# A change to a kernel

A Trainium2 kernel in Tile. Each change is traced through the code before it is run; then its result is given, and at the end why.

## The inputs

From the reference program:

~~~python
D_MODEL = 2048
BATCH = 1
SEQ = 256
DEPTH = 1
MIX_WIDTH = D_MODEL
ATTN_HEAD_DIM = 128
ATTN_WIDTH = MIX_WIDTH // 2
ATTN_HEADS = ATTN_WIDTH // ATTN_HEAD_DIM
MOBA_BLOCK = 256
MOBA_TOPK = 3
MOBA_QCHUNK = 32
REL_BUCKETS = 32
REL_MAX_DIST = 128
SSM_WIDTH = MIX_WIDTH - ATTN_WIDTH
SSM_HEAD_DIM = 64
SSM_HEADS = SSM_WIDTH // SSM_HEAD_DIM
SSM_GROUPS = 2
SSM_HEADS_PER_GROUP = SSM_HEADS // SSM_GROUPS
SSM_STATE = 128
SSM_CONV = 4
SSM_CHUNK = 128
SSM_CONV_CH = SSM_WIDTH + 2 * SSM_GROUPS * SSM_STATE
IN_COLS = 3 * ATTN_WIDTH + SSM_WIDTH + SSM_CONV_CH + SSM_HEADS
FFN_HIDDEN = 256 * (-(-8 * D_MODEL // (3 * 256)))
FFN_CONV = 3
NORM_EPS = 1e-6
NEG = -1e30
kernel_name = 'hybrid_moba_ssd_convffn'
_drawn_inputs = setup_inputs
def setup_inputs(seed: int = 0) -> dict:
    key = jax.random.key(seed)
    ks = jax.random.split(key, 18)
    f32 = jnp.float32
    def normal(k, shape, scale):
        return jax.random.normal(k, shape, f32) * scale
    def gain(k, width):
        return 1.0 + normal(k, (DEPTH, width), 0.02)
    x = normal(ks[0], (BATCH, SEQ, D_MODEL), 1.0)
    rel_bias = normal(ks[1], (REL_BUCKETS, ATTN_HEADS), 0.5)
    ln_mix_pre = gain(ks[2], D_MODEL)
    w_in = normal(ks[3], (DEPTH, D_MODEL, IN_COLS), D_MODEL ** -0.5)
    ssm_conv_w = normal(ks[4], (DEPTH, SSM_CONV, SSM_CONV_CH), SSM_CONV ** -0.5)
    ssm_conv_b = normal(ks[5], (DEPTH, SSM_CONV_CH), 0.02)
    dt0 = jnp.exp(jax.random.uniform(ks[6], (DEPTH, SSM_HEADS), f32, math.log(1e-3), math.log(1e-1)))
    dt_bias = dt0 + jnp.log(-jnp.expm1(-dt0))
    a_log = jnp.log(jax.random.uniform(ks[7], (DEPTH, SSM_HEADS), f32, 1.0, 16.0))
    d_skip = 1.0 + normal(ks[8], (DEPTH, SSM_HEADS), 0.1)
    ssm_norm_w = gain(ks[9], SSM_WIDTH)
    w_out = normal(ks[10], (DEPTH, MIX_WIDTH, D_MODEL), MIX_WIDTH ** -0.5)
    ln_mix_post = gain(ks[11], D_MODEL)
    ln_ffn_pre = gain(ks[12], D_MODEL)
    w_ffn_up = normal(ks[13], (DEPTH, D_MODEL, 2 * FFN_HIDDEN), D_MODEL ** -0.5)
    ffn_conv_w = normal(ks[14], (DEPTH, FFN_CONV, 2 * FFN_HIDDEN), FFN_CONV ** -0.5)
    ffn_conv_b = normal(ks[15], (DEPTH, 2 * FFN_HIDDEN), 0.02)
    w_ffn_down = normal(ks[16], (DEPTH, FFN_HIDDEN, D_MODEL), FFN_HIDDEN ** -0.5)
    ln_ffn_post = gain(ks[17], D_MODEL)
    return {'x': x, 'rel_bias': rel_bias, 'ln_mix_pre': ln_mix_pre, 'w_in': w_in,
            'ssm_conv_w': ssm_conv_w, 'ssm_conv_b': ssm_conv_b, 'dt_bias': dt_bias, 'a_log': a_log,
            'd_skip': d_skip, 'ssm_norm_w': ssm_norm_w, 'w_out': w_out, 'ln_mix_post': ln_mix_post,
            'ln_ffn_pre': ln_ffn_pre, 'w_ffn_up': w_ffn_up, 'ffn_conv_w': ffn_conv_w,
            'ffn_conv_b': ffn_conv_b, 'w_ffn_down': w_ffn_down, 'ln_ffn_post': ln_ffn_post}
def setup_inputs(seed=0):
    import zlib
    import numpy as np
    out = dict(_drawn_inputs(seed))
    spreads = {}
    factors = {'ssm_norm_w': 3.671,
     'ln_mix_post': 3.532,
     'ln_ffn_pre': 3.511,
     'ffn_conv_b': 3.477,
     'ln_ffn_post': 4.892}
    for name, (base, spread) in spreads.items():
        noise = np.random.default_rng([zlib.crc32(name.encode()), seed]).standard_normal(out[name].shape)
        drawn = base * np.exp(spread * noise) if base else spread * noise
        out[name] = jnp.asarray(drawn.astype(out[name].dtype))
    for name, factor in factors.items():
        out[name] = (out[name] * factor).astype(out[name].dtype)
    return out
~~~

## The kernel

This version passes the check below. Parts that the changes do not touch are left out, as marked.

~~~python
from contextlib import ExitStack
import numpy as np
import concourse.bass as bass
import concourse.tile as tile
from concourse import mybir
from concourse._compat import with_exitstack
F32 = mybir.dt.float32
F32R = mybir.dt.float32r
I32 = mybir.dt.int32
BF16 = mybir.dt.bfloat16
AF = mybir.ActivationFunctionType
ALU = mybir.AluOpType
AX = mybir.AxisListType
PSUM = bass.MemoryType.PSUM
DRAM = bass.MemoryType.DRAM
P = 128
D = 2048
S = 256
NT = S // P
KT = D // P
H = 8
SH = 16
SG = 2
FF = 5632
NF = FF // P
HALF = NF // 2
EPS = 1e-6
NEG = -1e30
QSCALE = 128.0 ** -0.5
UE = 1024
RELW = 384
RAWB = 4
SPLB = 4
WARM = 16
C3 = 88 + 24
PIECES = [(0, 256, 0), (1664, 2048, 1), (256, 640, 0), (640, 1152, 0), (1152, 1664, 0)]
V_MIXPOST, V_FFNPRE, V_FFNPOST, V_HEADS = 0, D, 2 * D, 3 * D
def f32(ap):
    return ap.bitcast(F32)
class Weights:
    def __init__(self, nc, pool, units):
        self.nc, self.pool, self.units = nc, pool, units
        self.fetched, self.ready, self.place = 0, [], {}
    def split(self, raw, hi, lo, i, s):
        nc = self.nc
        nc.sync.dma_start(out=raw[:, s], in_=self.units[i][:, s])
        nc.scalar.copy(hi[:, s], raw[:, s])
        nc.vector.tensor_tensor(lo[:, s], raw[:, s], f32(hi[:, s]), op=ALU.subtract)
    def tiles(self, i):
        raw = self.pool.tile([P, UE], F32, name="raw", tag="raw", bufs=RAWB)
        if i in self.place:
            hi, lo = self.place[i]
        else:
            hi, lo = (self.pool.tile([P, UE], F32R, name="w" + n, tag="w" + n, bufs=SPLB)
                      for n in ("hi", "lo"))
        self.ready.append((hi, lo))
        return raw, hi, lo, i
    def begin(self, n):
        self.fetched = n
        return [self.tiles(i) for i in range(n)]
    def fetch(self):
        while self.fetched < len(self.units):
            i = self.fetched
            self.fetched += 1
            self.split(*self.tiles(i), slice(0, UE))
            if i not in self.place:
                return
    def take(self):
        while not self.ready:
            self.fetch()
        return self.ready.pop(0)
@with_exitstack
def decoder_layer(ctx, tc, x, xT, win, wdt, wout, wup, wdown, relb, vec, cols, mconv, fconv,
                  consts, onehot, out):
    nc = tc.nc
    ctx.enter_context(nc.allow_non_contiguous_dma(reason="overlapping rows of the bias table"))
    pers = ctx.enter_context(tc.tile_pool(name="pers", bufs=1))
    wp = ctx.enter_context(tc.tile_pool(name="wp", bufs=1))
    acc = ctx.enter_context(tc.tile_pool(name="acc", bufs=4, space=PSUM))
    msc = ctx.enter_context(tc.tile_pool(name="msc", bufs=4, space=PSUM))
    aux = nc.gpsimd.dma_start
    def row_bcast(off, n):
        return bass.AP(tensor=vec.tensor, offset=vec.offset + off, ap=[[0, P], [1, n]])
    def psum(name):
        return msc.tile([P, 512], F32, name=name, tag="m")
    def tok(t):
        return slice(t * P, (t + 1) * P)
    def chunk(c):
        return slice(c * 512, (c + 1) * 512)
    def rsqrt(a, meanwhile=None):
        w = a.shape[-1]
        y, q, r = (pers.tile([P, w], F32, name="rs" + n, tag=f"rs{n}{w}", bufs=4) for n in "yqr")
        nc.gpsimd.tensor_tensor(y, a, mhalf[:, :w], op=ALU.pow)
        if meanwhile:
            meanwhile()
        if w == 1:
            nc.vector.scalar_tensor_tensor(q, y, a, y, op0=ALU.mult, op1=ALU.mult)
        else:
            nc.vector.tensor_tensor(q, y, y, op=ALU.mult)
            nc.vector.tensor_tensor(q, q, a, op=ALU.mult)
        nc.vector.tensor_scalar(q, q, -0.5, 1.5, op0=ALU.mult, op1=ALU.add)
        nc.vector.tensor_tensor(r, y, q, op=ALU.mult)
        return r
    def mean_rsqrt(src, inv):
        w = src.shape[-1]
        a = pers.tile([P, w], F32, name="rsa", tag=f"rsa{w}", bufs=4)
        nc.vector.tensor_scalar(a, src, inv, EPS, op0=ALU.mult, op1=ALU.add)
        return rsqrt(a)
    def early_sum(parts):
        a, b = (pers.tile([P, 1], F32, name="es" + n, tag="es" + n, bufs=2) for n in "ab")
        nc.vector.tensor_reduce(a, parts, axis=AX.X, op=ALU.add)
        nc.vector.tensor_scalar(b, a, 1.0 / D, EPS, op0=ALU.mult, op1=ALU.add)
        return b
    def late_rsqrt(part, early, meanwhile):
        a = pers.tile([P, 1], F32, name="rsa", tag="rsa1", bufs=4)
        nc.vector.tensor_scalar(a, part, 1.0 / D, early, op0=ALU.mult, op1=ALU.add)
        return rsqrt(a, meanwhile)
    def along_tokens(dst, rs):
        ps = psum("prb")
        for t in range(NT):
            nc.tensor.transpose(ps[:, tok(t)], rs[t].to_broadcast([P, P]), ident)
        nc.scalar.copy(dst, ps[:, :S])
    junk = pers.tile([P, 512], F32, name="junk")
    def square_sum(dst, src):
        nc.scalar.activation(junk, src, AF.Square, accum_out=dst)
    def split_evac(dst, k, ts, ps):
        hi, lo = dst[:, k, 0, ts], dst[:, k, 1, ts]
        nc.scalar.copy(hi, ps)
        nc.vector.tensor_tensor(lo, ps, f32(hi), op=ALU.subtract)
    def split_scaled(dst, k, ts, src, w):
        hi, lo = dst[:, k, 0, ts], dst[:, k, 1, ts]
        nc.scalar.activation(hi, src, AF.Copy, scale=w)
        nc.vector.scalar_tensor_tensor(lo, src, w, f32(hi), op0=ALU.mult, op1=ALU.subtract)
    def cols_part(ps, w, aT, k, j):
        s = tok(j)
        nc.tensor.matmul(ps, w[0][:, s], aT[:, k, :, :], start=(k == 0), stop=False)
        end[0] = nc.tensor.matmul(ps[:, :S], w[1][:, s], aT[:, k, 0, :], start=False,
                                  stop=(k == KT - 1)).ins
    def cols_tok(ps, w, aT, k, j, t):
        s = tok(j)
        both = ps.rearrange("p (b c) -> p b c", b=2)[:, :, tok(t)]
        nc.tensor.matmul(both, w[0][:, s], aT[:, k, :, tok(t)], start=(t == 0 and k == 0),
                         stop=False)
        if t == NT - 1:
            nc.tensor.matmul(ps[:, :S], w[1][:, s], aT[:, k, 0, :], start=False,
                             stop=(k == KT - 1))
    def cols_sum(dst, ps):
        nc.scalar.copy(dst, ps[:, S:])
        nc.vector.tensor_tensor(dst, ps[:, :S], dst, op=ALU.add)
    pending, end = [], [None]
    def defer(units, fn, *args):
        pending.append([units, fn, args])
    def tick():
        ws.fetch()
        for p in pending:
            p[0] -= 1
        due = [p for p in pending if p[0] <= 0]
        pending[:] = [p for p in pending if p[0] > 0]
        for _, fn, args in due:
            with tc.issue_after(end[0]):
                fn(*args)
    def cols_tile(ps, aT):
        for u in range(2):
            w = ws.take()
            for j in range(8):
                cols_part(ps, w, aT, u * 8 + j, j)
            tick()
    def cols_first(pss, aT, after):
        for k in range(KT):
            w = ws.take()
            for i, ps in enumerate(pss):
                cols_part(ps, w, aT, k, i)
            tick()
            after(k)
    def cols_pair(pss, aT):
        w = [[ws.take() for _ in pss] for _ in range(2)]
        for t in range(NT):
            for u in range(2):
                for j in range(8):
                    for i, ps in enumerate(pss):
                        cols_tok(ps, w[u][i], aT, u * 8 + j, j, t)
                if t == NT - 1:
                    for _ in pss:
                        tick()
    def col_psum():
        return acc.tile([P, 512], F32, name="pa", tag="a")
    def chunk_psums():
        return [acc.tile([P, 512], F32, name="pa", tag="a") for _ in range(NT)]
    def rows_part(ps, w, aT, k0, t, first, last):
        for j in range(2):
            s = chunk(j)
            a, b = aT[:, k0 + j, 0, tok(t)], aT[:, k0 + j, 1, tok(t)]
            nc.tensor.matmul(ps, a, w[0][:, s], start=(first and j == 0), stop=False)
            nc.tensor.matmul(ps, a, w[1][:, s], start=False, stop=False)
            end[0] = nc.tensor.matmul(ps, b, w[0][:, s], start=False,
                                      stop=(last and j == 1)).ins
    def rows_chunk(pss, aT, kts, first=True, last=True, done=None):
        n = len(kts)
        for i in range(n):
            w = ws.take()
            for t in range(NT):
                rows_part(pss[t], w, aT, kts[i], t, first and i == 0, last and i == n - 1)
            tick()
        if done:
            for t in range(NT):
                done(t, pss[t])
    def rows_staggered(pss, aT, kts, done, late, first=True):
        n = len(kts) - 8
        for i in range(n):
            w = ws.take()
            for t in range(NT):
                rows_part(pss[t], w, aT, kts[i], t, first and i == 0, False)
            tick()
        tail = [ws.take() for _ in range(8)]
        for t, order in ((0, range(8)), (1, (4, 5, 6, 7, 0, 1, 2, 3))):
            for o, j in enumerate(order):
                rows_part(pss[t], tail[j], aT, kts[n + j], t, first and n == 0 and o == 0, o == 7)
                if t == 1:
                    if j >= 4:
                        tick()
                    if o in late:
                        late[o]()
            done(t, pss[t])
    ws = Weights(nc, wp, [win[i] for i in range(win.shape[0])]
                 + [wout[i] for i in range(wout.shape[0])]
                 + [w for half in range(2)
                    for w in [wup[half * 88 + i] for i in range(88)]
                    + [wdown[half * 44 + i] for i in range(44)]])
    cstt = pers.tile([P, 2 * P + SH], F32, name="cst")
    ident, tri = (cstt[:, i * P:(i + 1) * P] for i in range(2))
    fold = cstt[:2 * SH, 2 * P:]
    ones = tri[:, P - 1:P]
    cw = pers.tile([P, 40], F32, name="cw")
    lnm, lnf, nw = cw[:, :KT], cw[:, KT:2 * KT], cw[:, 2 * KT:]
    mhalf = pers.tile([P, 2], F32, name="mhalf")
    nc.vector.memset(mhalf, -0.5)
    warm = pers.tile([P, 2], F32, name="warm")
    nc.scalar.activation(warm, mhalf, AF.Exp)
    rbc = pers.tile([P, S], F32, name="rbc", tag="rbc", bufs=1)
    zero = pers.tile([P, S], BF16, name="zero")
    nc.vector.memset(zero, 0.0)
    idle = psum("idle")
    for _ in range(WARM):
        nc.tensor.matmul(idle[:, :S], zero[:, :P], zero, start=True, stop=True)
    hT = pers.tile([P, KT, 2, S], F32R, name="hT", tag="h", bufs=1)
    with ExitStack() as mctx:
        mx = mctx.enter_context(tc.tile_pool(name="mx", bufs=1))
        mT = mx.tile([P, KT, 2, S], F32R, name="mT")
        with ExitStack() as actx:
            ax = actx.enter_context(tc.tile_pool(name="ax", bufs=1))
            dr = actx.enter_context(tc.tile_pool(name="dr", bufs=1, space=DRAM))
            xr = pers.tile([P, KT, S], F32, name="xr", tag="mm", bufs=1)
            nc.scalar.dma_start(out=cw, in_=cols)
            def load_x(g, n):
                nc.sync.dma_start(out=xr[:, g:g + n, :], in_=xT[:, g:g + n, :])
                for k in range(g, g + n):
                    split_scaled(hT, k, slice(0, S), xr[:, k, :], lnm[:, k:k + 1])
            wdr = ax.tile([P, KT, SH], F32, name="wdr")
            wd = ax.tile([P, KT, 2 * SH], F32R, name="wd")
            hv = ax.tile([P, 3, SH], F32, name="hv")
            mch = ax.tile([P, 12, 5], F32, name="mch")
            rb = ax.tile([33, H], F32, name="rb")
            oh = ax.tile([33, RELW], F32, name="oh", tag="rel", bufs=1)
            xsq = pers.tile([P, NT, D], F32, name="xsq", tag="xt", bufs=1)
            ssx = ax.tile([P, NT], F32, name="ssx")
            def load_small():
                nc.sync.dma_start(out=wdr, in_=wdt)
                nc.scalar.copy(wd[:, :, :SH], wdr)
                nc.vector.tensor_tensor(wd[:, :, SH:], wdr, f32(wd[:, :, :SH]), op=ALU.subtract)
                for dst, src in ((hv, row_bcast(V_HEADS, 48)), (mch, mconv), (cstt, consts),
                                 (rb, relb), (oh, onehot)):
                    nc.sync.dma_start(out=dst, in_=src)
                nc.vector.tensor_scalar(mch, mch, 0.5, None, op0=ALU.mult)
                nc.scalar.activation(aneg, hv[:, 1, :], AF.Exp)
                nc.vector.tensor_scalar(aneg, aneg, -1.0, None, op0=ALU.mult)
            def load_rows(t):
                nc.sync.dma_start(out=xsq[:, t, :], in_=x[0, tok(t), :])
                nc.scalar.activation(xsq[:, t, :], xsq[:, t, :], AF.Square,
                                     accum_out=ssx[:, t:t + 1])
            rr = ax.tile([P, NT], F32, name="rr")
            rh = ax.tile([P, NT], F32, name="rh")
            aneg = ax.tile([P, SH], F32, name="aneg")
            def token_rms():
                nc.vector.tensor_copy(rr, mean_rsqrt(ssx, 1.0 / D))
                nc.vector.tensor_scalar(rh, rr, 0.5, None, op0=ALU.mult)
# ... lines 286 to 295 left out
            def after(k):
                if k % 2 == 0 and k < 10:
                    load_x(6 + k, 2)
                elif k == 5:
                    load_small()
                elif k in (7, 9):
                    load_rows((k - 7) // 2)
                elif k == 13:
                    token_rms()
# ... lines 305 to 311 left out
            dsb = ax.tile([2 * SH, S], F32, name="dsb")
            nc.scalar.copy(dsb, pd)
            def small(name):
                return ax.tile([P, NT, SH], F32, name=name)
            dts, adt, acs, nacs = (small(n) for n in ("dts", "adt", "acs", "nacs"))
            dec, eacs = (ax.tile([P, SH], F32, name=n) for n in ("dec", "eacs"))
            rows = pers.tile([P, NT, SG, 8, P], F32, name="rows", tag="mm", bufs=1)
            acsT = ax.tile([2 * SH, NT, P], F32R, name="acsT")
            foldr = ax.tile([2 * SH, SH], F32R, name="foldr")
# ... lines 321 to 342 left out
            def decays():
                pc = psum("pc").rearrange("p (i c) -> p i c", c=SH)
                for t in range(NT):
                    nc.tensor.matmul(pc[:, t, :], tri, adt[:, t, :], start=True, stop=True)
                nc.tensor.matmul(pc[:, 2, :], ones.to_broadcast([P, P]), adt[:, 0, :], start=True,
                                 stop=True)
                nc.vector.tensor_copy(acs, pc[:, :NT, :])
                nc.vector.tensor_scalar(nacs, acs, -1.0, None, op0=ALU.mult)
                nc.vector.tensor_tensor(dec, pc[:, 2, :], acs[:, 0, :], op=ALU.subtract)
                nc.scalar.activation(dec, dec, AF.Exp)
                nc.scalar.activation(eacs, acs[:, 1, :], AF.Exp)
            def decay_rows():
                both = ax.tile([P, NT, 2, SH], F32R, name="both")
                hi, lo = both[:, :, 0, :], both[:, :, 1, :]
                nc.vector.tensor_copy(hi, acs)
                nc.vector.tensor_tensor(lo, acs, f32(hi), op=ALU.subtract)
                nc.vector.tensor_copy(foldr, fold)
                pat = psum("pat")
                for t in range(NT):
                    nc.tensor.transpose(pat[:2 * SH, tok(t)],
                                        f32(both[:, t, :, :].rearrange("p i h -> p (i h)")), ident)
                nc.vector.tensor_copy(acsT.rearrange("p t c -> p (t c)"), pat[:2 * SH, :S])
            def conv_mix(f, u, dst):
                wv = mch[:, f, :]
                c, th = (ax.tile([P, S], F32, name="cm" + n, tag="cv", bufs=5) for n in "ct")
                nc.vector.tensor_tensor(u, u, rbc, op=ALU.mult)
                nc.scalar.activation(c, u, AF.Identity, scale=wv[:, 3:4], bias=wv[:, 4:5])
                for sh in (1, 2, 3):
                    nc.vector.scalar_tensor_tensor(c[:, sh:], u[:, :S - sh], wv[:, 3 - sh:4 - sh],
                                                   c[:, sh:], op0=ALU.mult, op1=ALU.add)
                nc.scalar.activation(th, c, AF.Tanh)
                nc.vector.scalar_tensor_tensor(dst, th, 1.0, c, op0=ALU.add, op1=ALU.mult)
            bc = ax.tile([P, 4, S], F32, name="bc")
            xs = [ax.tile([P, 1024], F32, name=f"xs{t}") for t in range(NT)]
            btok = ax.tile([P, SG, P], F32, name="btok")
            cbT = ax.tile([P, NT, SG, P], F32, name="cbT")
            def b_and_c():
                pbt = psum("pbt").rearrange("p (g c) -> p g c", c=P)
                for g in range(SG):
                    nc.tensor.transpose(pbt[:, g, :], bc[:, g, :P], ident)
                nc.scalar.copy(btok, pbt[:, :SG, :])
                pcb = psum("pcb").rearrange("p (t g c) -> p t g c", t=NT, g=SG)
                for t in range(NT):
                    for g in range(SG):
                        nc.tensor.matmul(pcb[:, t, g, :], bc[:, g, tok(t)],
                                         bc[:, 2 + g, tok(t)], start=True, stop=True)
                mask = tri[:, None, None, :].to_broadcast([P, NT, SG, P])
                nc.vector.tensor_tensor(cbT, pcb, mask, op=ALU.mult)
            def x_tokens(f, xsT):
                px = psum("px")
                for t in range(NT):
                    nc.tensor.transpose(px[:, tok(t)], xsT[:, tok(t)], ident)
                for t in range(NT):
                    nc.scalar.copy(xs[t][:, tok(f)], px[:, tok(t)])
            def bias_rows():
                pr = psum("pr")
                nc.tensor.matmul(pr[:H, :RELW], rb, oh, start=True, stop=True)
                rv = ax.tile([H, RELW], F32, name="rv", tag="rel", bufs=1)
                nc.vector.tensor_copy(rv, pr[:H, :RELW])
                rd = dr.tile([H, RELW], F32, name="rd")
                aux(out=rd, in_=rv)
                aux(out=bias, in_=bass.AP(tensor=rd.tensor, offset=rd.offset,
                                          ap=[[1, P], [RELW, H], [1, S]]))
            bv = pers.tile([P, 2, D], F32, name="bv", tag="xt", bufs=1)
            bias = bv[:, 0, :].rearrange("p (h c) -> p h c", h=H)
            v = bv[:, 1, :].rearrange("p (t c) -> p t c", t=NT)
            def per_head(ap):
                return ap[:, :, None].to_broadcast([P, 8, 64])
            def heads(ap):
                return ap.rearrange("p (h d) -> p h d", d=64)
            prev = ax.tile([P, SG, 512], F32, name="prev")
# ... lines 414 to 430 left out
            def ssd_mask(g, i):
                for t in range(NT):
                    seg = rows[:, t, g, i:i + 2, :]
                    nc.vector.tensor_tensor(seg, seg,
                                            cbT[:, t, g, :][:, None, :].to_broadcast([P, 2, P]),
                                            op=ALU.mult)
            def ssd_inputs(t, g):
                hs = slice(g * 8, g * 8 + 8)
                xg = xs[t][:, chunk(g)]
                xc = ax.tile([P, 512], F32, name="xc", tag="xc", bufs=4)
# ... lines 441 to 443 left out
                if t == 0:
                    xd = ax.tile([P, 512], F32, name="xd", tag="xc", bufs=4)
# ... lines 446 to 448 left out
            def ssd_diag(t, g):
                xg = xs[t][:, chunk(g)]
                py = psum("py")
                for i in range(8):
                    nc.tensor.matmul(py[:, i * 64:(i + 1) * 64], rows[:, t, g, i, :],
                                     xcs[t, g][:, i * 64:(i + 1) * 64], start=True, stop=True)
                nc.vector.tensor_tensor(xg, xg, py, op=ALU.add)
                if t == 0:
                    pst = psum("pst")
                    nc.tensor.matmul(pst, btok[:, g, :], xcs[g], start=True, stop=True)
                    nc.scalar.copy(prev[:, g, :], pst)
            def ssd_off(g):
                xg = xs[1][:, chunk(g)]
                po = psum("po")
                nc.tensor.matmul(po, bc[:, 2 + g, tok(1)], prev[:, g, :], start=True, stop=True)
                yo = ax.tile([P, 512], F32, name="yo", tag="xc", bufs=4)
                nc.vector.tensor_tensor(heads(yo), heads(po),
                                        per_head(eacs[:, g * 8:g * 8 + 8]), op=ALU.mult)
                nc.vector.tensor_tensor(xg, xg, yo, op=ALU.add)
            xsTs = [ax.tile([P, S], F32, name="xsT", tag="xsT", bufs=4) for _ in range(4)]
# ... lines 469 to 490 left out
            def v_out(c):
                def fn(t, ps):
                    nc.scalar.activation(v[:, t, chunk(c)], ps, AF.Copy, scale=rr[:, t:t + 1])
                return fn
            for c in range(2):
                rows_chunk(chunk_psums(), hT, range(0, KT, 2), done=v_out(c))
            for f in range(4, 8):
                pa = col_psum()
                cols_tile(pa, hT)
                xsT = ax.tile([P, S], F32, name="xsT", tag="xsT", bufs=4)
# ... lines 501 to 508 left out
            def gate(c):
                def fn(t, ps):
                    sz = ax.tile([P, 512], F32, name="sz", tag="sz", bufs=2)
                    nc.scalar.activation(sz, ps, AF.Tanh, scale=rh[:, t:t + 1])
                    nc.vector.scalar_tensor_tensor(sz, sz, 1.0, ps, op0=ALU.add, op1=ALU.mult)
                    gate_norm(c, t, sz)
                return fn
            def gate_norm(c, t, sz):
                y = xs[t][:, chunk(c)]
                nc.vector.scalar_tensor_tensor(y, sz, rh[:, t:t + 1], y, op0=ALU.mult,
                                               op1=ALU.mult)
                sg = ax.tile([P, 1], F32, name="sg", tag="sg", bufs=2)
                square_sum(sg, y)
                rg = mean_rsqrt(sg, 1.0 / 512)
                nc.vector.tensor_scalar(y, y, rg, None, op0=ALU.mult)
                defer(3, gate_out, c, t)
            def gate_out(c, t):
                y = xs[t][:, chunk(c)]
                pt = psum("pyt").rearrange("p (j c) -> p j c", c=P)
                for j in range(4):
                    nc.tensor.transpose(pt[:, j, :], y[:, tok(j)], ident)
                for j in range(4):
                    k = c * 4 + j
                    split_scaled(mT, 8 + k, tok(t), pt[:, j, :], nw[:, k:k + 1])
            def logits(h, qT, kT):
# ... lines 534 to 536 left out
                pm = ax.tile([P, 3 * P], F32, name="pm", tag="pm", bufs=3)
# ... lines 538 to 540 left out
                st = ax.tile([P, 4], F32, name="st", tag="st", bufs=2)
# ... lines 542 to 552 left out
            def transposed(h, pm):
                pt = psum("ppt")
                for j, i in enumerate((0, 2, 1)):
                    nc.tensor.transpose(pt[:, tok(j)], pm[:, tok(i)], ident)
                pT = ax.tile([P, 3 * P], F32, name="pT", tag="pm", bufs=3)
                nc.scalar.copy(pT, pt[:, :3 * P])
                defer(1, values, h, pT)
            def values(h, pT):
                po = psum("pav")
                nc.tensor.matmul(po[:, :S], v[:, 0, tok(h)], pT[:, :S], start=True, stop=False)
                nc.tensor.matmul(po[:, :P], v[:, 1, tok(h)], pT[:, S:], start=False, stop=True)
                split_evac(mT, h, slice(0, S), po[:, S - 1::-1])
            def head(h):
                pq = col_psum()
                cols_tile(pq, hT)
                qT, kT = (ax.tile([P, S], F32, name=n, tag="qk", bufs=4) for n in ("qT", "kT"))
                cols_sum(kT, pq)
                nc.vector.scalar_tensor_tensor(qT, kT[:, ::-1], QSCALE, rbc[:, ::-1],
                                               op0=ALU.mult, op1=ALU.mult)
                pk = col_psum()
                cols_tile(pk, hT)
                cols_sum(kT, pk)
                nc.vector.tensor_tensor(kT, kT, rbc, op=ALU.mult)
                defer(2, logits, h, qT, kT)
            for h in range(2):
                head(h)
            for c in range(2):
                rows_chunk(chunk_psums(), hT, range(0, KT, 2), done=gate(c))
            for h in range(2, H):
                head(h)
            lo, hi = range(8, KT, 2), range(0, 8, 2)
            first = [chunk_psums() for _ in range(2)]
            for c in range(2):
                rows_chunk(first[c], mT, lo, last=False)
            assert not pending
        mm = pers.tile([P, NT, D], F32, name="mm", tag="mm", bufs=1)
        xt = pers.tile([P, NT, D], F32, name="xt", tag="xt", bufs=1)
        for t in range(NT):
            aux(out=xt[:, t, :], in_=x[0, tok(t), :])
        px = mctx.enter_context(tc.tile_pool(name="px", bufs=1))
        wpost = px.tile([P, D], F32, name="wpost")
        aux(out=wpost, in_=row_bcast(V_MIXPOST, D))
        lnrow = px.tile([P, D], F32, name="lnrow")
        aux(out=lnrow, in_=row_bcast(V_FFNPRE, D))
        own = [px.tile([P, 4, UE], F32R, name=f"own{c}") for c in "hl"]
        ws.place.update({C3 + i: (own[0][:, i, :], own[1][:, i, :]) for i in range(4)})
        ss = [[pers.tile([P, 4], F32, name=f"ss{n}{t}") for t in range(NT)] for n in range(3)]
        ss1 = pers.tile([P, NT, 4], F32, name="ss1")
        h2 = pers.tile([P, KT, 2, S], F32R, name="h2", tag="h", bufs=1)
        def post(c):
            def fn(t, ps):
                square_sum(ss[0][t][:, c:c + 1], ps)
                nc.vector.tensor_tensor(mm[:, t, chunk(c)], ps, wpost[:, chunk(c)], op=ALU.mult)
            return fn
        def last_post(t, ps):
            square_sum(ss[0][t][:, 3:4], ps)
            last = mm[:, t, chunk(3)]
            r = late_rsqrt(ss[0][t][:, 3:4], early[t], lambda: nc.vector.tensor_tensor(
                last, ps, wpost[:, chunk(3)], op=ALU.mult))
            if t == 1:
                for q in range(3):
                    hl = px.tile([P, 512], F32, name="hl", tag="hl", bufs=4)
                    nc.vector.scalar_tensor_tensor(hl, mwl[q], r, xl[q], op0=ALU.mult, op1=ALU.add)
                    features(t, q, hl)
            for q in ((0, 1, 2, 3), (3, 0, 1, 2))[t]:
                x1 = xt[:, t, chunk(q)]
                nc.vector.scalar_tensor_tensor(x1, mm[:, t, chunk(q)], r, x1, op0=ALU.mult,
                                               op1=ALU.add)
                if t == 0 or q == 3:
                    hl = px.tile([P, 512], F32, name="hl", tag="hl", bufs=4)
                    eng = nc.vector if t == 1 else nc.gpsimd
                    eng.tensor_tensor(hl, x1, lnrow[:, chunk(q)], op=ALU.mult)
                    hls.append(hl)
                    if t == 1:
                        features(t, q, hl)
            if t == 0:
                for q in range(3):
                    nc.gpsimd.tensor_tensor(xl[q], xt[:, 1, chunk(q)], xl[q], op=ALU.mult)
            else:
                second_rms()
        def weighted(q):
            nc.gpsimd.tensor_tensor(mwl[q], mm[:, 1, chunk(q)], lnrow[:, chunk(q)], op=ALU.mult)
        mwl = [wpost[:, chunk(q)] for q in range(3)]
        xl = [lnrow[:, chunk(q)] for q in range(3)]
        def features(t, q, hl):
            pt = psum("pxt").rearrange("p (j c) -> p j c", c=P)
            for j in range(4):
                nc.tensor.transpose(pt[:, j, :], hl[:, tok(j)], ident)
            split_evac(h2, slice(q * 4, q * 4 + 4), tok(t), pt)
        def second_rms():
            for t in range(NT):
                for q in range(4):
                    square_sum(ss1[:, t, q:q + 1], xt[:, t, chunk(q)])
            a = pers.tile([P, NT], F32, name="sum1")
            nc.vector.tensor_reduce(a, ss1, axis=AX.X, op=ALU.add)
            sums.append(mean_rsqrt(a, 1.0 / D))
        hls, sums = [], []
        for c in range(2):
            rows_chunk(first[c], mT, hi, first=False, done=post(c))
            weighted(c)
        both = list(lo) + list(hi)
        rows_chunk(chunk_psums(), mT, both, done=post(2))
        weighted(2)
        early = [early_sum(ss[0][t][:, :3]) for t in range(NT)]
        rows_staggered(chunk_psums(), mT, both, last_post,
                       {5: lambda: features(0, 0, hls[0]),
                        6: lambda: [features(0, q, hls[q]) for q in (1, 2)],
                        7: lambda: features(0, 3, hls[3])})
    fp = ctx.enter_context(tc.tile_pool(name="fp", bufs=1))
    fcv = fp.tile([P, 2 * NF, 4], F32, name="fcv")
    aux(out=fcv, in_=fconv)
    wpo = fp.tile([P, D], F32, name="wpo")
    aux(out=wpo, in_=row_bcast(V_FFNPOST, D))
    gT = fp.tile([P, HALF, 2, S], F32R, name="gT")
    fa = pers.tile([P, NT, D], F32, name="fa", tag="mm", bufs=1)
    rb2 = pers.tile([P, S], F32, name="rb2", tag="rbc", bufs=1)
    def conv_ffn(f, ps):
        wv = fcv[:, f, :]
        u, c = (fp.tile([P, S], F32, name="cf" + n, tag="cf", bufs=8) for n in "uc")
        cols_sum(u, ps)
        nc.vector.tensor_tensor(u, u, rb2, op=ALU.mult)
        nc.scalar.activation(c, u, AF.Identity, scale=wv[:, 2:3], bias=wv[:, 3:4])
        for sh in (1, 2):
            nc.vector.scalar_tensor_tensor(c[:, sh:], u[:, :S - sh], wv[:, 2 - sh:3 - sh],
                                           c[:, sh:], op0=ALU.mult, op1=ALU.add)
        return c
    fearly = []
    def fdone(half, c):
        def fn(t, ps):
            f = fa[:, t, chunk(c)]
            if half == 0:
                nc.scalar.copy(f, ps)
                return
            m = ps
            if c < 2:
                nc.vector.tensor_tensor(f, ps, f, op=ALU.add)
                m = f
            square_sum(ss[2][t][:, c:c + 1], m)
            def scale():
                nc.vector.tensor_tensor(f, m, wpo[:, chunk(c)], op=ALU.mult)
            if c < 3:
                scale()
                return
            r = late_rsqrt(ss[2][t][:, 3:4], fearly[t], scale)
            for i, (q, e, eng) in enumerate(PIECES):
                o, x1 = fa[:, t, q:e], xt[:, t, q:e]
                if eng:
                    nc.scalar.activation(o, o, AF.Copy, scale=r)
                    nc.gpsimd.tensor_tensor(x1, x1, o, op=ALU.add)
                else:
                    nc.vector.scalar_tensor_tensor(x1, o, r, x1, op0=ALU.mult, op1=ALU.add)
                (nc.sync if i % 2 else nc.scalar).dma_start(out=out[0, tok(t), q:e], in_=x1)
        return fn
    def gated(i, pg, pu):
        cg = conv_ffn(i, pg)
        nc.scalar.activation(cg, cg, AF.Gelu_apprx_tanh)
        cu = conv_ffn(NF + i, pu)
        k = i % HALF
        nc.vector.tensor_tensor(cu, cg, cu, op=ALU.mult)
        split_evac(gT, k, slice(0, S), cu)
    held = []
    for half in range(2):
        for i in range(half * HALF, (half + 1) * HALF):
            pg, pu = col_psum(), col_psum()
            if i == 0:
                cols_pair([pg, pu], h2)
                defer(2, lambda: along_tokens(rb2, [sums[0][:, t:t + 1] for t in range(NT)]))
                defer(2, gated, i, pg, pu)
            else:
                cols_tile(pg, h2)
                cols_tile(pu, h2)
                gated(i, pg, pu)
        if half == 1:
            own = pers.tile([P, 4, 2, UE], F32R, name="own", tag="h", bufs=1)
            n = len(ws.units) - 8
            ws.place.update({n + i: (own[:, i, 0, :], own[:, i, 1, :]) for i in range(4)})
        for c in range(4):
            if half == 0 and c >= 2:
                held.append([psum("ph") for _ in range(NT)])
                rows_chunk(held[-1], gT, range(0, HALF, 2), last=False)
            elif half == 1 and c == 2:
                rows_chunk(held[0], gT, range(0, HALF, 2), first=False, done=fdone(1, c))
            elif half == 1 and c == 3:
                fearly += [early_sum(ss[2][t][:, :3]) for t in range(NT)]
                rows_staggered(held[1], gT, range(0, HALF, 2), fdone(1, 3), {}, first=False)
            else:
                rows_chunk(chunk_psums(), gT, range(0, HALF, 2), done=fdone(half, c))
def _cols_units(w):
    k, n = w.shape
    a = w.reshape(k // 1024, 8, P, n // P, P)
    return np.ascontiguousarray(a.transpose(3, 0, 2, 1, 4)).reshape(-1, P, UE)
def _rows_units(w):
    k, n = w.shape
    a = w.reshape(k // 256, 2, P, n // 512, 512)
    return np.ascontiguousarray(a.transpose(3, 0, 2, 1, 4)).reshape(n // 512, k // 256, P, UE)
def _one_hot():
    n = np.arange(256)
    nf = np.maximum(n, 1).astype(np.float32)
    large = 16 + (np.log(nf / np.float32(16)) / np.float32(np.log(8.0)) * np.float32(16)).astype(np.int32)
    bucket = np.where(n < 16, n, np.minimum(large, 31))
    oh = np.zeros((33, RELW), np.float32)
    for m in range(RELW):
        d = 255 - m
        oh[bucket[d] if d >= 0 else 32, m] = 1.0
    return oh
def _constants():
    i = np.arange(P)
    c = np.zeros((P, 2 * P + SH), np.float32)
    c[i, i] = 1.0
    c[:, P:2 * P] = i[:, None] <= i[None, :]
    j = np.arange(2 * SH)
    c[j, 2 * P + j % SH] = 1.0
    return c
def kernel(**inputs):
    import concourse.bacc as bacc
    from concourse.bass_utils import run_bass_kernel_spmd
    a = {n: np.asarray(v) for n, v in inputs.items()}
    w_in, w_out, w_up, w_down = (a[n][0] for n in ("w_in", "w_out", "w_ffn_up", "w_ffn_down"))
    def cols(w):
        return _cols_units(w)
    def rows(w):
        return _rows_units(w).reshape(-1, P, UE)
    q, k = (cols(w_in[:, o:o + 1024]).reshape(H, 2, P, UE) for o in (0, 1024))
    first = np.concatenate([w_in[:, 5120:5632], w_in[:, 4096:4608]], axis=1)
    qk = np.stack([q, k], axis=1).reshape(H, -1, P, UE)
    win = np.concatenate([first.reshape(KT, P, UE), rows(w_in[:, 2048:3072]),
                          cols(w_in[:, 4608:5120]), qk[:2].reshape(-1, P, UE),
                          rows(w_in[:, 3072:4096]), qk[2:].reshape(-1, P, UE)])
    wdt = np.ascontiguousarray(w_in[:, 5632:].reshape(KT, P, SH).transpose(1, 0, 2))
    o = _rows_units(w_out)
    ssm, att = [4, 5, 6, 7], [0, 1, 2, 3]
    wout = np.concatenate([o[0, ssm], o[1, ssm], o[0, att], o[1, att],
                           o[2, ssm + att], o[3, ssm + att]])
    up = cols(w_up).reshape(2, NF, 2, P, UE)
    wup = np.ascontiguousarray(up.transpose(1, 0, 2, 3, 4)).reshape(-1, P, UE)
    wup[:4] = wup[[0, 2, 1, 3]]
    d = _rows_units(w_down).reshape(4, 2, HALF // 2, P, UE)
    wdown = np.ascontiguousarray(d.transpose(1, 0, 2, 3, 4)).reshape(-1, P, UE)
    def taps(w, b):
        t = np.concatenate([w[0], b], axis=0)
        return np.ascontiguousarray(t.reshape(t.shape[0], -1, P).transpose(2, 1, 0))
    f4 = np.float32
    arrays = {
        "x": a["x"],
        "xT": np.ascontiguousarray(a["x"][0].reshape(S, KT, P).transpose(2, 1, 0)),
        "win": win,
        "wdt": wdt,
        "wout": wout,
        "wup": wup,
        "wdown": wdown,
        "relb": np.concatenate([a["rel_bias"], np.full((1, H), NEG, f4)]),
# ... lines 804 to 811 left out
    }
    nc = bacc.Bacc("TRN2", target_bir_lowering=False, num_devices=1)
    args, feed = [], {}
    for name, arr in arrays.items():
        arr = np.ascontiguousarray(arr)
        feed[f"in_{name}_dram"] = arr
        args.append(nc.dram_tensor(f"in_{name}_dram", arr.shape, mybir.dt.from_np(arr.dtype),
                                   kind="ExternalInput").ap())
    args.append(nc.dram_tensor("out_0_dram", (1, S, D), F32, kind="ExternalOutput").ap())
    with tile.TileContext(nc) as tc:
        decoder_layer(tc, *args)
    r = run_bass_kernel_spmd(nc, [feed], core_ids=[0])
    return r.results[0]["out_0_dram"]
~~~

## The check

Each version is built for the chip and then run in the instruction-level simulator with its race detector on. The run must end, and the outputs must be finite and agree with the reference within bounds. A version can fail by a data race, a semaphore race, a deadlock, NaN or inf, wrong values, a read of memory that it has not written, or a refusal by the build. The simulator fills memory that was never written with NaN and refuses most reads of bytes that still belong to an earlier tile. Tile gives a tile its slot at its first write; tiles of one tag take their slots in the order in which the code first writes them, while other ready work may be reordered; a deadlock over slots is found when the kernel is built.

## Change 1, to the kernel above

~~~diff
--- before.py
+++ after.py
@@ -1,4 +1,4 @@
-from contextlib import ExitStack
+from contextlib import ExitStack, nullcontext
 import numpy as np
 import concourse.bass as bass
 import concourse.tile as tile
@@ -31,8 +31,9 @@
 RELW = 384
 RAWB = 4
 SPLB = 4
+HOLD = 7
+MORE = {"raw": 1, "whi": 4, "wlo": 3}
 WARM = 16
-C3 = 88 + 24
 PIECES = [(0, 256, 0), (1664, 2048, 1), (256, 640, 0), (640, 1152, 0), (1152, 1664, 0)]
 V_MIXPOST, V_FFNPRE, V_FFNPOST, V_HEADS = 0, D, 2 * D, 3 * D
 def f32(ap):
@@ -40,31 +41,37 @@
 class Weights:
     def __init__(self, nc, pool, units):
         self.nc, self.pool, self.units = nc, pool, units
-        self.fetched, self.ready, self.place = 0, [], {}
+        self.fetched, self.ready, self.more, self.base, self.behind = 0, [], None, 0, 0
+    def deepen(self, pool):
+        self.more, self.base, self.behind = pool, self.fetched, 3
     def split(self, raw, hi, lo, i, s):
         nc = self.nc
         nc.sync.dma_start(out=raw[:, s], in_=self.units[i][:, s])
         nc.scalar.copy(hi[:, s], raw[:, s])
         nc.vector.tensor_tensor(lo[:, s], raw[:, s], f32(hi[:, s]), op=ALU.subtract)
+    def place(self, i, n, bufs, dtype):
+        pool = self.pool
+        if self.more and (i - self.base) % (bufs + MORE[n]) < MORE[n]:
+            pool, bufs = self.more, MORE[n]
+        return pool.tile([P, UE], dtype, name=n, tag=n, bufs=bufs)
     def tiles(self, i):
-        raw = self.pool.tile([P, UE], F32, name="raw", tag="raw", bufs=RAWB)
-        if i in self.place:
-            hi, lo = self.place[i]
-        else:
-            hi, lo = (self.pool.tile([P, UE], F32R, name="w" + n, tag="w" + n, bufs=SPLB)
-                      for n in ("hi", "lo"))
+        raw = self.place(i, "raw", RAWB, F32)
+        hi, lo = (self.place(i, n, SPLB, F32R) for n in ("whi", "wlo"))
         self.ready.append((hi, lo))
         return raw, hi, lo, i
     def begin(self, n):
         self.fetched = n
         return [self.tiles(i) for i in range(n)]
     def fetch(self):
-        while self.fetched < len(self.units):
+        if self.fetched < len(self.units):
             i = self.fetched
             self.fetched += 1
             self.split(*self.tiles(i), slice(0, UE))
-            if i not in self.place:
-                return
+    def tick(self):
+        self.fetch()
+        if self.behind:
+            self.behind -= 1
+            self.fetch()
     def take(self):
         while not self.ready:
             self.fetch()
@@ -139,11 +146,12 @@
     def cols_tok(ps, w, aT, k, j, t):
         s = tok(j)
         both = ps.rearrange("p (b c) -> p b c", b=2)[:, :, tok(t)]
-        nc.tensor.matmul(both, w[0][:, s], aT[:, k, :, tok(t)], start=(t == 0 and k == 0),
-                         stop=False)
+        end[0] = nc.tensor.matmul(both, w[0][:, s], aT[:, k, :, tok(t)],
+                                  start=(t == 0 and k == 0), stop=False).ins
         if t == NT - 1:
-            nc.tensor.matmul(ps[:, :S], w[1][:, s], aT[:, k, 0, :], start=False,
-                             stop=(k == KT - 1))
+            end[0] = nc.tensor.matmul(ps[:, :S], w[1][:, s], aT[:, k, 0, :], start=False,
+                                      stop=(k == KT - 1)).ins
+        return end[0]
     def cols_sum(dst, ps):
         nc.scalar.copy(dst, ps[:, S:])
         nc.vector.tensor_tensor(dst, ps[:, :S], dst, op=ALU.add)
@@ -151,7 +159,7 @@
     def defer(units, fn, *args):
         pending.append([units, fn, args])
     def tick():
-        ws.fetch()
+        ws.tick()
         for p in pending:
             p[0] -= 1
         due = [p for p in pending if p[0] <= 0]
@@ -172,16 +180,20 @@
                 cols_part(ps, w, aT, k, i)
             tick()
             after(k)
-    def cols_pair(pss, aT):
-        w = [[ws.take() for _ in pss] for _ in range(2)]
-        for t in range(NT):
-            for u in range(2):
-                for j in range(8):
-                    for i, ps in enumerate(pss):
-                        cols_tok(ps, w[u][i], aT, u * 8 + j, j, t)
-                if t == NT - 1:
-                    for _ in pss:
-                        tick()
+    def cols_held(pss, aT):
+        w = []
+        def first():
+            w.extend(ws.take() for _ in range(2 * len(pss)))
+            for k in range(KT):
+                for i, ps in enumerate(pss):
+                    yield cols_tok(ps, w[k // 8 * len(pss) + i], aT, k, k % 8, 0)
+        def second(q):
+            for i, ps in enumerate(pss):
+                for k in range(q * 4, q * 4 + 4):
+                    cols_tok(ps, w[k // 8 * len(pss) + i], aT, k, k % 8, 1)
+                if q % 2:
+                    tick()
+        return first, second
     def col_psum():
         return acc.tile([P, 512], F32, name="pa", tag="a")
     def chunk_psums():
@@ -205,21 +217,20 @@
             for t in range(NT):
                 done(t, pss[t])
     def rows_staggered(pss, aT, kts, done, late, first=True):
-        n = len(kts) - 8
+        n = len(kts) - HOLD
         for i in range(n):
             w = ws.take()
             for t in range(NT):
                 rows_part(pss[t], w, aT, kts[i], t, first and i == 0, False)
             tick()
-        tail = [ws.take() for _ in range(8)]
-        for t, order in ((0, range(8)), (1, (4, 5, 6, 7, 0, 1, 2, 3))):
-            for o, j in enumerate(order):
-                rows_part(pss[t], tail[j], aT, kts[n + j], t, first and n == 0 and o == 0, o == 7)
+        tail = [ws.take() for _ in range(HOLD)]
+        for t in range(NT):
+            for j in range(HOLD):
+                rows_part(pss[t], tail[j], aT, kts[n + j], t, first and n + j == 0, j == HOLD - 1)
                 if t == 1:
-                    if j >= 4:
-                        tick()
-                    if o in late:
-                        late[o]()
+                    tick()
+                    if j in late:
+                        late[j]()
             done(t, pss[t])
     ws = Weights(nc, wp, [win[i] for i in range(win.shape[0])]
                  + [wout[i] for i in range(wout.shape[0])]
@@ -589,13 +600,12 @@
         xt = pers.tile([P, NT, D], F32, name="xt", tag="xt", bufs=1)
         for t in range(NT):
             aux(out=xt[:, t, :], in_=x[0, tok(t), :])
+        ws.deepen(ctx.enter_context(tc.tile_pool(name="wq", bufs=1, side="right")))
         px = mctx.enter_context(tc.tile_pool(name="px", bufs=1))
         wpost = px.tile([P, D], F32, name="wpost")
         aux(out=wpost, in_=row_bcast(V_MIXPOST, D))
         lnrow = px.tile([P, D], F32, name="lnrow")
         aux(out=lnrow, in_=row_bcast(V_FFNPRE, D))
-        own = [px.tile([P, 4, UE], F32R, name=f"own{c}") for c in "hl"]
-        ws.place.update({C3 + i: (own[0][:, i, :], own[1][:, i, :]) for i in range(4)})
         ss = [[pers.tile([P, 4], F32, name=f"ss{n}{t}") for t in range(NT)] for n in range(3)]
         ss1 = pers.tile([P, NT, 4], F32, name="ss1")
         h2 = pers.tile([P, KT, 2, S], F32R, name="h2", tag="h", bufs=1)
@@ -609,60 +619,62 @@
             last = mm[:, t, chunk(3)]
             r = late_rsqrt(ss[0][t][:, 3:4], early[t], lambda: nc.vector.tensor_tensor(
                 last, ps, wpost[:, chunk(3)], op=ALU.mult))
-            if t == 1:
-                for q in range(3):
-                    hl = px.tile([P, 512], F32, name="hl", tag="hl", bufs=4)
-                    nc.vector.scalar_tensor_tensor(hl, mwl[q], r, xl[q], op0=ALU.mult, op1=ALU.add)
-                    features(t, q, hl)
-            for q in ((0, 1, 2, 3), (3, 0, 1, 2))[t]:
+            for q in range(4):
                 x1 = xt[:, t, chunk(q)]
                 nc.vector.scalar_tensor_tensor(x1, mm[:, t, chunk(q)], r, x1, op0=ALU.mult,
                                                op1=ALU.add)
-                if t == 0 or q == 3:
-                    hl = px.tile([P, 512], F32, name="hl", tag="hl", bufs=4)
-                    eng = nc.vector if t == 1 else nc.gpsimd
-                    eng.tensor_tensor(hl, x1, lnrow[:, chunk(q)], op=ALU.mult)
-                    hls.append(hl)
-                    if t == 1:
-                        features(t, q, hl)
-            if t == 0:
-                for q in range(3):
-                    nc.gpsimd.tensor_tensor(xl[q], xt[:, 1, chunk(q)], xl[q], op=ALU.mult)
-            else:
-                second_rms()
-        def weighted(q):
-            nc.gpsimd.tensor_tensor(mwl[q], mm[:, 1, chunk(q)], lnrow[:, chunk(q)], op=ALU.mult)
-        mwl = [wpost[:, chunk(q)] for q in range(3)]
-        xl = [lnrow[:, chunk(q)] for q in range(3)]
-        def features(t, q, hl):
+                nc.vector.tensor_tensor(hls[t][q], x1, lnrow[:, chunk(q)], op=ALU.mult)
+        def hl_tiles():
+            return [px.tile([P, 512], F32, name="hl", tag="hl", bufs=4) for _ in range(4)]
+        def features(t, q, since=None):
             pt = psum("pxt").rearrange("p (j c) -> p j c", c=P)
-            for j in range(4):
-                nc.tensor.transpose(pt[:, j, :], hl[:, tok(j)], ident)
-            split_evac(h2, slice(q * 4, q * 4 + 4), tok(t), pt)
+            with ahead(since):
+                for j in range(4):
+                    nc.tensor.transpose(pt[:, j, :], hls[t][q][:, tok(j)], ident)
+                split_evac(h2, slice(q * 4, q * 4 + 4), tok(t), pt)
+        def ahead(since):
+            if since is None:
+                return nullcontext()
+            return tc.high_priority(offset=tc.cur_priority - since)
         def second_rms():
             for t in range(NT):
                 for q in range(4):
                     square_sum(ss1[:, t, q:q + 1], xt[:, t, chunk(q)])
             a = pers.tile([P, NT], F32, name="sum1")
             nc.vector.tensor_reduce(a, ss1, axis=AX.X, op=ALU.add)
-            sums.append(mean_rsqrt(a, 1.0 / D))
-        hls, sums = [], []
+            return mean_rsqrt(a, 1.0 / D)
+        hls = [hl_tiles()]
         for c in range(2):
             rows_chunk(first[c], mT, hi, first=False, done=post(c))
-            weighted(c)
         both = list(lo) + list(hi)
         rows_chunk(chunk_psums(), mT, both, done=post(2))
-        weighted(2)
         early = [early_sum(ss[0][t][:, :3]) for t in range(NT)]
-        rows_staggered(chunk_psums(), mT, both, last_post,
-                       {5: lambda: features(0, 0, hls[0]),
-                        6: lambda: [features(0, q, hls[q]) for q in (1, 2)],
-                        7: lambda: features(0, 3, hls[3])})
+        since = []
+        def done(t, ps):
+            if t == 0:
+                last_post(t, ps)
+                since.append(tc.cur_priority)
+        begun = [col_psum() for _ in range(2)]
+        pss = chunk_psums()
+        rows_staggered(pss, mT, both, done, {HOLD - 4 + q: lambda q=q: features(0, q) for q in range(4)})
+        begun += [psum("pq") for _ in range(2)]
+        held_first, held_second = cols_held(begun, h2)
+        marks = list(held_first())
+        hls.append(hl_tiles())
+        with ahead(since[0]):
+            last_post(1, pss[1])
+        for q, mark in ((0, marks[48]), (1, marks[63])):
+            with tc.issue_after(mark):
+                features(1, q, since[0])
+        for q in range(4):
+            held_second(q)
+            if q < 2:
+                with tc.issue_after(end[0]):
+                    features(1, q + 2, since[0])
+        sums = second_rms()
     fp = ctx.enter_context(tc.tile_pool(name="fp", bufs=1))
     fcv = fp.tile([P, 2 * NF, 4], F32, name="fcv")
     aux(out=fcv, in_=fconv)
-    wpo = fp.tile([P, D], F32, name="wpo")
-    aux(out=wpo, in_=row_bcast(V_FFNPOST, D))
     gT = fp.tile([P, HALF, 2, S], F32R, name="gT")
     fa = pers.tile([P, NT, D], F32, name="fa", tag="mm", bufs=1)
     rb2 = pers.tile([P, S], F32, name="rb2", tag="rbc", bufs=1)
@@ -712,20 +724,18 @@
         split_evac(gT, k, slice(0, S), cu)
     held = []
     for half in range(2):
-        for i in range(half * HALF, (half + 1) * HALF):
+        if half == 0:
+            along_tokens(rb2, [sums[:, t:t + 1] for t in range(NT)])
+            for i in range(2):
+                defer(1 + 2 * i, gated, i, *begun[2 * i:2 * i + 2])
+        for i in range(max(2, half * HALF), (half + 1) * HALF):
             pg, pu = col_psum(), col_psum()
-            if i == 0:
-                cols_pair([pg, pu], h2)
-                defer(2, lambda: along_tokens(rb2, [sums[0][:, t:t + 1] for t in range(NT)]))
-                defer(2, gated, i, pg, pu)
-            else:
-                cols_tile(pg, h2)
-                cols_tile(pu, h2)
-                gated(i, pg, pu)
+            cols_tile(pg, h2)
+            cols_tile(pu, h2)
+            gated(i, pg, pu)
         if half == 1:
-            own = pers.tile([P, 4, 2, UE], F32R, name="own", tag="h", bufs=1)
-            n = len(ws.units) - 8
-            ws.place.update({n + i: (own[:, i, 0, :], own[:, i, 1, :]) for i in range(4)})
+            wpo = pers.tile([P, D], F32, name="wpo", tag="h", bufs=1)
+            aux(out=wpo, in_=row_bcast(V_FFNPOST, D))
         for c in range(4):
             if half == 0 and c >= 2:
                 held.append([psum("ph") for _ in range(NT)])
@@ -785,7 +795,7 @@
                            o[2, ssm + att], o[3, ssm + att]])
     up = cols(w_up).reshape(2, NF, 2, P, UE)
     wup = np.ascontiguousarray(up.transpose(1, 0, 2, 3, 4)).reshape(-1, P, UE)
-    wup[:4] = wup[[0, 2, 1, 3]]
+    wup[:8] = wup[[0, 2, 4, 6, 1, 3, 5, 7]]
     d = _rows_units(w_down).reshape(4, 2, HALF // 2, P, UE)
     wdown = np.ascontiguousarray(d.transpose(1, 0, 2, 3, 4)).reshape(-1, P, UE)
     def taps(w, b):
~~~

### Trace

1. Hunks in order.
- `nullcontext` imported; `HOLD = 7`, `MORE` added, `C3` removed.
- `Weights`: `place` chooses `wp` or the new pool `wq` for tags `raw`, `whi`, `wlo`; `fetch` takes one unit; `tick` fetches twice for three ticks after `deepen`.
- `cols_tok` records `end[0]`; `tick` calls `ws.tick()`.
- `cols_held` replaces `cols_pair`: it takes `2 * len(pss)` units and holds them.
- `rows_staggered` holds 7 units, in plain order.
- `ws.deepen` opens `wq` on the right side; the `own` tiles in `px` go.
- `last_post` writes `hls[t][q]` (tag `hl`, 4 slots) on VectorE; `weighted`, `mwl`, `xl` go; `features` gains a priority block.
- New section: `begun` (two tiles of tag `a`, two of tag `m`), `pss`, `marks`, `held_second`, `sums`.
- `wpo` moves to `pers`, tag `h`; the FFN loop starts at i = 2; the last `own` goes.
- Host: `wup[:8]` is permuted.

2. Weight slots after `deepen`, with j = i − base.
- `raw`: j % 5 < 1 goes to `wq` (1 slot), the rest to `wp` (4 slots).
- `whi`: j % 8 < 4 goes to `wq` (4), the rest to `wp` (4). Any 8 consecutive units hold 4 and 4, so unit j reuses the slot of unit j − 8.
- `wlo`: j % 7 < 3 goes to `wq` (3), the rest to `wp` (4). Any 7 consecutive units hold 3 and 4, so `lo` of unit j needs the slot of unit j − 7.
- At most 8 `hi` tiles and 7 `lo` tiles can be live together.

3. `rows_staggered` in the mixer: `both` has 8 entries, n = 1, the tail holds 7 units. Seven `hi` and seven `lo` tiles fit the counts of step 2. Later fetches wait for the t = 1 matmuls, whose inputs are all resident. `late` has keys 3, 4, 5, 6, all inside `range(7)`, so `features(0, q)` runs for q = 0..3. `first and n + j == 0` is false in the tail, and i = 0 carried `start` for both banks. In the FFN call `range(0, 22, 2)` has 11 entries, n = 4, tail 7: the same fit.

4. `cols_held(begun, h2)`: `len(pss)` = 4, so `first` takes 8 units, U0..U7. Do 8 held units deadlock on 7 `lo` slots?
- `first` runs `cols_tok(..., 0)`, which reads only `w[0]`: the `w[1]` matmul sits under `if t == NT - 1`. Eight `hi` tiles fit the 8 slots; the slot of U7 is freed by the last tail unit at the end of t = 1.
- In `split`, `hi` comes from `raw` on ScalarE and does not depend on `lo`.
- `lo` of U7 needs the slot of `lo` of U0. Its readers are the `w[1]` matmuls for i = 0, k = 0..7: `held_second(0)` and `held_second(1)`.
- `lo` of U7 is first read at index `k // 8 * 4 + i` = 7, so k ≥ 8, i = 3, in `held_second(2)`. That follows `held_second(1)`, so no cycle arises from data.
- The `lo` subtract for U7 is written early in the source, but it has no slot until U0 is released; other ready work may pass it. `held_second(0)` and `(1)` need `features(1, 0)`, `features(1, 1)` and `last_post(1)`, none of which writes a `wlo` tile.
- The first tick in `held_second(1)` fetches later units; their `raw` slots come free as `lo` subtracts complete, and U7 holds only one of five. The chain opens at the last U0 `lo` matmul.

5. PSUM tag `a`, 4 slots. `first` takes four tiles, released after `post(0)`, `post(1)`; the c = 2 pair follows. Then `begun[0:2]` are created before `pss`, but `pss` is written first, in `rows_staggered`, and takes two slots. `begun[0]`, `begun[1]` are first written in `held_first`, when the c = 2 pair is gone: `pss[0]`, `pss[1]`, `begun[0]`, `begun[1]` make four. `pss[1]` is released by `last_post(1, pss[1])`. At i = 2, `pg` and `pu` take the two `pss` slots. `cols_tile(pg)` ticks twice: `gated(0)` fires at tick 1 and frees `begun[0:2]`; `gated(1)` fires at tick 3, inside `cols_tile(pu)`. The i = 3 pair has its slots.

6. PSUM tag `m`, 4 slots. Four `pxt` tiles for t = 0 rotate, then `begun[2]`, `begun[3]` hold two slots until `gated(1)`. The four `pxt` tiles for t = 1 and `prb` rotate through the other two, each released by its own `split_evac` or copy. The four `ph` tiles come after i = 21, long after `gated(1)`.

7. Accumulation bits. Each `begun` tile has its own bank. The k = 0, t = 0 matmul has `start` and writes columns 0–127 and 256–383. The Trainium skill, PSUM — Partial Sum Buffer, states that this clears the bits of the whole bank and that a later matmul overwrites where the bit is clear. In `second`, k = 0 writes columns 128–255 and 384–511 fresh, then the `lo` matmul adds over 0–255, all set by then. Each k = 0..15 appears once per tile; `stop` falls on k = 15.

8. Reads of `h2`. The `lo` matmul reads `aT[:, k, 0, :]`, both token halves. `held_second(0)` reads k = 0..3, written by `features(1, 0)`; q = 1 reads k = 4..7 from `features(1, 1)`; both are traced before the loop. `features(1, 2)` is traced after q = 0 and `features(1, 3)` after q = 1, ahead of q = 2 and q = 3. `marks` has 16 × 4 = 64 entries, so indices 48 and 63 exist. The `issue_after` edges point from later transposes to earlier matmuls that do not depend on them.

9. Tag `hl`. `hls[0]` is written in `last_post(0)` and read by `features(0, q)` during t = 1. `hls[1]` takes those four slots afterwards. Values: `x1 = mm * r + x`, `hl = x1 * lnrow`; with `weighted` and `xl` removed, `wpost` and `lnrow` stay unmodified. `second_rms` runs after both `last_post` calls, and `rb2` is written by `along_tokens` before `gated(0)` is traced.

10. Host order. The original order is g0u0, g0u1, up0u0, up0u1, g1u0, g1u1, up1u0, up1u1. Indices `[0, 2, 4, 6, 1, 3, 5, 7]` give the u = 0 units of g0, up0, g1, up1, then their u = 1 units. This matches `k // 8 * 4 + i` and `begun[2 * i:2 * i + 2]` as (pg, pu). Fetch order stays sequential, and `take` fetches when `ready` is empty.

11. `wpo` takes the single `h` slot after the last `cols_tile(pu, h2)` of half 1; 8 KiB fits the 32 KiB slot. Its first read is `scale()` in `fdone(1, 0)`, after the DMA; half 0 returns earlier.

12. Space. `wq` is 8 × 4 KiB = 32 KiB. In the `px` phase it replaces two `own` tiles of 16 KiB each. In the FFN phase it adds 32 KiB and `wpo` removes 8: `pers` about 73, `wp` 48, `wq` 32, `fp` 44 + 8 + 1.4, near 207 KiB. In bytes: `h` 32768, `mm` 16384, `xt` 16384, `cst` 1088, `cw` 160, `rbc` 1024, `zero` 512, `junk` 2048, about 46 small tiles at 32 = 1472, `ss1` 32: 71872. Adding 49152, 32768 and 54656 gives 208448 against about 212992. The `px` phase has `mT` 32768 plus 24576 in place of 54656: 211136, the same total as before the change.

13. The deciding lines of `kernel`, `logits`, `ssd_decay`, `ssd_inputs`, `time_steps` are partly left out; the diff does not touch them.

14. No certain fault was found. The riskiest new access is `lo` of U7, held against 7 slots; `if t == NT - 1` in `cols_tok` and the q order of `second` should close it. A slot deadlock at build remains the possible failure, then space. The version is expected to pass.

Verdict before the run: it passes the check (chance of passing: 66 in 100).

### Result

The version passed the check.

## Why change 1 passed

A near version deadlocked:

~~~text
DeadlockException: Deadlock detected!
Tile wpo_9407 (needed by I-9408, InstDMACopy from kernel.py::738) is waiting for a slot of tag 'h' of pool 'pers' (bufs=1); all of that tag's slots are held by h2_3082.
Tile whi_3613 (needed by I-3616, InstTensorCopy from kernel.py::50) is waiting for a slot of tag 'whi' (without tag= or offset=, a tile's tag is its name) of pool 'wp' (bufs=4); all of that tag's slots are held by whi_3505, whi_3560, whi_3579, whi_3598.
[cut]
~~~

From that version to this one:

~~~diff
--- before.py
+++ after.py
@@ -33,5 +33,5 @@
 SPLB = 4
 HOLD = 7
-MORE = {"raw": 2, "whi": 3, "wlo": 3}
+MORE = {"raw": 1, "whi": 4, "wlo": 3}
 WARM = 16
 PIECES = [(0, 256, 0), (1664, 2048, 1), (256, 640, 0), (640, 1152, 0), (1152, 1664, 0)]
@@ -44,5 +44,5 @@
         self.fetched, self.ready, self.more, self.base, self.behind = 0, [], None, 0, 0
     def deepen(self, pool):
-        self.more, self.base, self.behind = pool, self.fetched, MORE["whi"]
+        self.more, self.base, self.behind = pool, self.fetched, 3
     def split(self, raw, hi, lo, i, s):
         nc = self.nc
~~~

The fragile place is `cols_held(begun, h2)`. With four banks, `first` takes `2 * len(pss)` = 8 units and reads `w[0]` of all eight at t = 0. Each `hi` tile is released only by its t = 1 matmul in `second`, and the TensorE order ties `second` to the end of `first`: `features(1, 1)` is issued after `marks[63]`, and `held_second(1)`, the last reader of the first unit, needs it. So eight `whi` tiles must be live together. The rule comes from the code: `place` gives a tag `bufs + MORE[n]` slots. `"whi": 4` with `SPLB = 4` makes exactly 8. Seven `wlo` slots suffice because `w[1]` is read only under `if t == NT - 1`, and the first unit's `lo` is released before the eighth's is read.

The near version had `"whi": 3`, so 7 slots. Its message shows `whi_3613` waiting for tag `whi` of `wp` with all four slots held; it is likely the eighth held unit, waiting on a slot that `second` frees, while `second` waits on `marks[63]`, which reads that unit. `wpo_9407` waiting on `h2_3082` is likely downstream: `h2` keeps unfinished readers. That deadlock was found at build, so no program existed. This version's pass is a simulator result; a chip run is not run.

The trace in hindsight. The forecast was right. Steps 2 and 4 decided it: 8 `hi` slots for 8 held units, 7 `lo` slots closed by the t = 1 condition. Step 14 ranked `lo` as riskiest; the near run shows `whi` has no spare slot either.

Step 12's byte sums add up, but its "`pers` about 73" and "near 207 KiB" disagree with them: 71872 bytes is about 70 KiB and 208448 bytes about 204 KiB. The result settles both open doubts: no slot deadlock, and space fits.

To carry over. When a change holds several weight units across two passes, count per tag how many tiles must be live together from first write to last read, and compare with the slots of each pool that serves the tag; the slots summed over the pools serve for this only where, as with `place` here, any run of as many consecutive units as there are slots fills each pool's count exactly; `hi` and `lo` tags need separate counts.
